# A change to a kernel

A Trainium2 kernel in Tile. Each change is traced through the code before it is run; then its result is given, and at the end why.

## The inputs

From the reference program:

~~~python
D_MODEL = 2048
BATCH = 1
SEQ = 256
DEPTH = 1
D_MIX = D_MODEL
D_MLSTM = D_MIX // 2
D_HGRN = D_MIX - D_MLSTM
M_HEADS = 4
M_DV = D_MLSTM // M_HEADS
M_DQK = M_DV // 2
H_HEADS = 8
H_DH = D_HGRN // H_HEADS
CONV_W = 4
CHUNK = 64
D_FF = int(math.ceil(8 * D_MODEL / 3 / 256)) * 256
N_MOD = 6
EPS = 1e-5
DEEPNORM_ALPHA = (2 * DEPTH) ** 0.25
DEEPNORM_BETA = (8 * DEPTH) ** -0.25
IN_COLS = (2 * M_HEADS * M_DQK,
           D_MLSTM,
           D_MLSTM,
           M_HEADS,
           M_HEADS,
           D_HGRN,
           D_HGRN,
           D_HGRN,
           D_HGRN)
D_IN = sum(IN_COLS)
SPLIT_IDX = tuple(int(s) for s in np.cumsum(IN_COLS)[:-1])
kernel_name = "hymba_mlstm_hgrn2_deepnorm_adaln"
_first_inputs = setup_inputs
_narrow_inputs = setup_inputs
~~~

The reference program's inputs, by name, type and shape:

~~~text
x: float32 [1, 256, 2048]
c: float32 [1, 2048]
w_mod: float32 [1, 2048, 12288]
b_mod: float32 [1, 12288]
w_in: float32 [1, 2048, 7176]
conv_w: float32 [1, 4, 1024]
conv_b: float32 [1, 1024]
b_igate: float32 [1, 4]
b_fgate: float32 [1, 4]
mlstm_norm_w: float32 [1, 1024]
hgrn_norm_w: float32 [1, 1024]
lb_logits: float32 [1, 1024]
w_out: float32 [1, 2048, 2048]
ln1_g: float32 [1, 2048]
ln1_b: float32 [1, 2048]
w_gate: float32 [1, 2048, 5632]
w_up: float32 [1, 2048, 5632]
w_down: float32 [1, 5632, 2048]
ln2_g: float32 [1, 2048]
ln2_b: float32 [1, 2048]
~~~

## The kernel

This version passes the check below.

~~~python
import concourse.bass as bass
from concourse import mybir
F32 = mybir.dt.float32
F32R = mybir.dt.float32r
U8 = mybir.dt.uint8
AF = mybir.ActivationFunctionType
ALU = mybir.AluOpType
P = 128
T = 256
D = 2048
KT = D // P
DFF = 5632
FB = DFF // P
ALPHA = 2.0 ** 0.25
EPS = 1e-5
TINY = 2.0**-63
LOGMAX = 43.5
LEVELS = (2, 4, 8, 16, 32)
SECT = {"fq": 3080, "qk": 0, "i": 5128, "g": 6152, "v": 1024, "o": 2048}
ORDER = ("qk", "g", "i", "v")
def stages(*ends):
    out, done = [], {}
    for names, end in ends:
        for n in names.split():
            for i in range(1 if n == "fq" else 2):
                out.append((n, i, done.get((n, i), 0), end))
                done[n, i] = end
    return out
STAGES = stages(("fq qk g i v", 4), ("qk g i v", 8), ("fq qk g i v", 16), ("o", 16))
LAG = 0
FIRST = 34
MIX = (("qk g i", "first"), ("v", "second"), ("o", "p last n"))
NATIVE = ((), ())
PRI = dict(w=400, e=0, m=-200, c=2500)
SKEW = 14
PK = {}
_at = 0
for _n, _w in (("bmod", 96), ("cw", 32), ("cb", 8), ("mn", 8), ("hn", 8), ("lb", 8), ("l1g", 16), ("l1b", 16), ("l2g", 16), ("l2b", 16), ("big", 1), ("bfg", 1), ("c", 16)):
    PK[_n] = (_at, _at + _w)
    _at += _w
NPK = _at
NCST = 320
NMK = 384
PE_SECT = ()
DVE_SECT = ()
RATE = (0.45, 0.4, 0.5)
CFG = dict(big=10, med=10, wr=4, mr=2, wh=5, wl=5, s5=4, t=3, cm=2)
def win_plan():
    plan = []
    def cols(s, i, k0, n):
        c0 = SECT[s] + 512 * i
        for k in range(k0, k0 + n, 4):
            if s in "iv":
                plan.extend([(k, 2, c0, 512), (k + 2, 2, c0, 512)])
            else:
                plan.extend([(k, 4, c0, 256), (k, 4, c0 + 256, 256)])
    for s, i, k0, k1 in STAGES:
        if s == "fq":
            for k in range(k0, k1):
                for c in range(2):
                    plan.append((k, 1, SECT["fq"] + 1024 * c, 1024))
        else:
            cols(s, i, k0, k1 - k0)
    return plan
def build(nc, tc, d):
    from contextlib import ExitStack
    with ExitStack() as ctx:
        cst = ctx.enter_context(tc.tile_pool(name="cst", bufs=1))
        wr = ctx.enter_context(tc.tile_pool(name="wr", bufs=CFG["wr"]))
        wh = ctx.enter_context(tc.tile_pool(name="wh", bufs=CFG["wh"]))
        wl = ctx.enter_context(tc.tile_pool(name="wl", bufs=CFG["wl"]))
        mr = ctx.enter_context(tc.tile_pool(name="mr", bufs=CFG["mr"]))
        big = ctx.enter_context(tc.tile_pool(name="big", bufs=CFG["big"]))
        med = ctx.enter_context(tc.tile_pool(name="med", bufs=CFG["med"]))
        sm = ctx.enter_context(tc.tile_pool(name="sm", bufs=2))
        psp = ctx.enter_context(tc.tile_pool(name="psp", bufs=8, space=bass.MemoryType.PSUM))
        cnt = [0]
        def A(dt=F32, n=2048, name="a"):
            cnt[0] += 1
            return big.tile([P, n], dt, tag="a", name=f"{name}{cnt[0]}")
        def M(n=1024, name="m", dt=F32):
            cnt[0] += 1
            return med.tile([P, n], dt, tag="m", name=f"{name}{cnt[0]}")
        def ps():
            cnt[0] += 1
            return psp.tile([P, 512], F32, tag="ps", name=f"ps{cnt[0]}")
        def S(n, tag, p=P, bufs=None, dt=F32):
            cnt[0] += 1
            kw = {} if bufs is None else {"bufs": bufs}
            return sm.tile([p, n], dt, tag=tag, name=f"{tag}{cnt[0]}", **kw)
        sets = {AF.Exp: "natural_log_exp_and_others", AF.Ln: "natural_log_exp_and_others", AF.Silu: "silu_and_others", AF.Sigmoid: "sigmoid_and_others"}
        table = {"set": None, "load": None, "used": []}
        order = mybir.DependencyInfo(mybir.DependencyClass.NoSync, mybir.DependencyReason.DATA)
        def use_set(f):
            if table["set"] == sets[f]:
                return
            load = nc.scalar.preload_act_table_set(sets[f]).ins
            for i in table["used"]:
                tc.add_manual_dep(load, i.name, order, reason="table")
            table.update(set=sets[f], load=load, used=[])
        def act(out, in_, f, **kw):
            if f in sets:
                use_set(f)
            i = nc.scalar.activation(out, in_, f, **kw).ins
            if f in sets:
                tc.add_manual_dep(i, table["load"].name, order, reason="table")
                table["used"].append(i)
            return i
        tt = nc.vector.tensor_tensor
        ts = nc.vector.tensor_scalar
        stt = nc.vector.scalar_tensor_tensor
        mm = nc.tensor.matmul
        cb = cst.tile([P, D], F32, name="cb")
        nc.sync.dma_start(cb, d["c"].broadcast_to([P, D]))
        pk = cst.tile([P, NPK], F32, name="pk")
        nc.sync.dma_start(pk, d["pk"])
        kc = cst.tile([P, NCST], F32, name="kc")
        kr = cst.tile([P, 256], F32R, name="kr")
        mk = cst.tile([P, NMK], U8, name="mk")
        def pc(n, i=0, w=1):
            return pk[:, PK[n][0] + i : PK[n][0] + i + w]
        ident = kc[:, 0:128]
        eps = cst.tile([P, 1], F32, name="eps")
        nc.gpsimd.memset(eps, EPS)
        ones = {}
        for n in (128, 256):
            ones[n] = cst.tile([P, P], F32, name=f"ones{n}")
            nc.gpsimd.memset(ones[n], 1.0 / n)
        one = cst.tile([P, P], F32, name="one1")
        nc.gpsimd.memset(one, 1.0)
        for i in range(2):
            o = cb[:, 1024 * i : 1024 * i + 1024]
            act(o, o, AF.Silu)
        init = cst.tile([P, 96], F32, name="init")
        nc.vector.tensor_copy(init, pc("bmod", 0, 96))
        for s in (1, 2, 4, 5):
            ts(init[:, 16 * s : 16 * s + 16], pc("bmod", 16 * s, 16), 1.0, None, ALU.add)
        ca = cst.tile([P, 16], F32, name="ca")
        act(ca, pc("c", 0, 16), AF.Silu)
        modc = cst.tile([P, 96], F32, name="modc")
        def mod(j):
            t = mr.tile([P, D], F32, tag="m", name=f"m{j}")
            nc.sync.dma_start(t, d["wmod"][j])
            table["mod"] = nc.vector.tensor_tensor_reduce(t, t, cb, 1.0, init[:, j : j + 1], ALU.mult, ALU.add, modc[:, j : j + 1]).ins
            yield
        def run(gen):
            for _ in gen:
                pass
        def mod_pe(i, s):
            acc = psp.tile([P, 512], F32, tag="ps", name=f"mp{s}")
            for k in range(KT):
                t = mr.tile([P, 2048], F32, tag="m", name=f"mk{s}_{k}")
                nc.sync.dma_start(t, d["wmk"][KT * i + k])
                for j in range(4):
                    mm(acc[32 * j : 32 * j + 32, :], ca[:, k : k + 1].broadcast_to([P, 32]), t[:, 512 * j : 512 * j + 512], start=k == 0, stop=k == KT - 1, tile_position=(0, 32 * j), skip_group_check=True)
                if k < KT - 1:
                    yield
            row = S(512, "s5", bufs=CFG["s5"])
            act(row, acc, AF.Copy)
            o = ps()
            for j in range(4):
                nc.tensor.transpose(o[:, P * j : P * j + P], row[:, P * j : P * j + P], ident)
            for j in range(4):
                c = slice(16 * s + j, 16 * s + 16, 4)
                tt(modc[:, c], o[:, P * j : P * j + P : 32], init[:, c], ALU.add)
            yield
        def col(s, k):
            return modc[:, 16 * s + k : 16 * s + k + 1]
        def wtile(src, n=2048, cut=1024):
            for a in range(0, n, cut):
                m = min(cut, n - a)
                cnt[0] += 1
                r = wr.tile([P, 1024], F32, tag="w", name=f"wr{cnt[0]}")
                nc.sync.dma_start(r[:, :m], src[a // cut][:, :m])
                h = wh.tile([P, 1024], F32R, tag="h", name=f"wh{cnt[0]}")
                l = wl.tile([P, 1024], F32R, tag="l", name=f"wl{cnt[0]}")
                with tc.high_priority(PRI["w"]):
                    act(h[:, :m], r[:, :m], AF.Copy)
                    tt(l[:, :m], r[:, :m], h[:, :m].bitcast(F32), ALU.subtract)
                yield h, l
        def wraw(src):
            for a in range(2):
                cnt[0] += 1
                r = wr.tile([P, 1024], F32, tag="w", name=f"wr{cnt[0]}")
                nc.sync.dma_start(r, src[a])
                yield r, None
        def gN(bank, w, nk, n, u, k0, first, last):
            for b in range(n // P):
                o = bank[:, b * T : b * T + T]
                for k in range(nk):
                    mm(o, w[:, k * n + b * P : k * n + b * P + P], kt(u, k0 + k), start=first and k == 0 and b == 0, stop=last and k == nk - 1, skip_group_check=True)
        def split(hi, lo, src):
            act(hi, src, AF.Copy)
            tt(lo, src, hi.bitcast(F32), ALU.subtract)
        def pair(n):
            return [A(F32R, name=f"{n}h{i}") for i in range(2)], [A(F32R, name=f"{n}l{i}") for i in range(2)]
        def kt(tiles, k):
            if len(tiles) > 2:
                return tiles[k]
            t = tiles[k // 8]
            return t[:, (k % 8) * T : (k % 8) * T + T]
        def gB(banks, h, l, nk, n, uh, ul, k0, first, last):
            for b in range(n // P):
                o = banks[b // 2][:, (b % 2) * T : (b % 2) * T + T]
                for k in range(nk):
                    wsl = slice(k * n + b * P, k * n + b * P + P)
                    st = first and k == 0 and b % 2 == 0
                    en = last and k == nk - 1
                    mm(o, h[:, wsl], kt(uh, k0 + k), start=st, stop=False, skip_group_check=True)
                    mm(o, h[:, wsl], kt(ul, k0 + k), start=False, stop=False, skip_group_check=True)
                    mm(o, l[:, wsl], kt(uh, k0 + k), start=False, stop=en, skip_group_check=True)
        def gA(banks, h, l, nk, n, uh, ul, k0, first, last):
            for t in range(2):
                o = banks[t][:, :n]
                for k in range(nk):
                    w = slice(k * n, k * n + n)
                    a = kt(uh, k0 + k)[:, t * P : t * P + P]
                    b = kt(ul, k0 + k)[:, t * P : t * P + P]
                    mm(o, a, h[:, w], start=first and k == 0, stop=False, skip_group_check=True)
                    mm(o, a, l[:, w], start=False, stop=False, skip_group_check=True)
                    mm(o, b, h[:, w], start=False, stop=last and k == nk - 1, skip_group_check=True)
        uh, ul = pair("u")
        xt = {}
        def make_u(k):
            u = S(T, "t", bufs=CFG["t"])
            if k % 4 == 0:
                xt["t"] = M(name="xT")
                nc.sync.dma_start(xt["t"], d["x"][k // 4])
            act(u, xt["t"][:, (k % 4) * T : (k % 4) * T + T], AF.Identity, scale=col(1, k), bias=col(0, k))
            split(kt(uh, k), kt(ul, k), u)
        acc = {"q": A(name="q"), "f": A(name="f"), "i": A(name="i"), "g": A(name="g"), "qk": A(name="qk"), "v": A(name="v")}
        def evac(g, s, i, b):
            if s == "fq":
                o = acc["q" if i < 4 else "f"][:, (i % 4) * 512 : (i % 4) * 512 + 512]
            elif s in "iv":
                o = acc[s][:, i[1] * 1024 + i[0] * 512 : i[1] * 1024 + i[0] * 512 + 512]
            else:
                o = acc[s][:, i * 512 : i * 512 + 512]
            with tc.high_priority(PRI["e"]):
                if g == 0:
                    act(o, b, AF.Copy)
                else:
                    tt(o, b, o, ALU.add)
        wi = [0]
        def next_win():
            i = wi[0]
            wi[0] += 1
            return wtile(d["win"][i])
        lbt = S(32, "lbt", bufs=1)
        lb, oml = lbt[:, 16:24], lbt[:, 24:32]
        def lower_bound():
            e, pr = lbt[:, 0:8], lbt[:, 8:16]
            tt(e, pc("lb", 0, 8), pc("lb", 0, 8), ALU.subtract)
            act(e, e, AF.Exp)
            nc.vector.reciprocal(pr, e)
            tt(pr, pr, e, ALU.mult)
            tt(lb, pr, pr, ALU.subtract)
            ts(oml, lb, -1.0, 1.0, ALU.mult, ALU.add)
        todo = [k for k in range(KT) for _ in range(3)]
        def prep(n):
            while len(todo) > 3 * (KT - n):
                k = todo.pop(0)
                w = len(todo) % 3
                if w == 2:
                    run(mod(16 + k))
                elif w == 1:
                    run(mod(k))
                else:
                    make_u(k)
        def fq_part(k0, k1):
            banks = [ps() for _ in range(8)]
            for k in range(k0, k1):
                prep(k + 1)
                if k == 3:
                    nc.sync.dma_start(kc, d["kc"])
                    mf = M(NMK, name="mf")
                    nc.sync.dma_start(mf, d["mk"])
                    nc.vector.tensor_copy(mk, mf)
                    act(kr[:, 0:P], ident, AF.Copy)
                    act(kr[:, P:], kc[:, 192:320], AF.Copy)
                for c, (h, l) in enumerate(next_win()):
                    gB(banks[4 * c : 4 * c + 4], h, l, 1, 1024, uh, ul, k, k == k0, k == k1 - 1)
                    yield
            if k1 == KT:
                next(ga)
            for i in range(8):
                evac(k0, "fq", i, banks[i])
        def tile_part(s, i, k0, k1):
            banks = [ps(), ps()]
            prep(k1)
            for k in range(k0, k1, 4):
                for c, (h, l) in enumerate(next_win()):
                    if s in "iv":
                        gA(banks, h, l, 2, 512, uh, ul, k + 2 * c, k == k0 and c == 0, k == k1 - 4 and c == 1)
                    else:
                        gB(banks[c : c + 1], h, l, 4, 256, uh, ul, k, k == k0, k == k1 - 4)
                    yield
            for j in range(2):
                evac(k0, s, (i, j) if s in "iv" else 2 * i + j, banks[j])
        def part(s, i, k0, k1):
            return fq_part(k0, k1) if s == "fq" else tile_part(s, i, k0, k1)
        def work(st):
            return sum((k1 - k0) * (4 if s == "fq" else 1) for s, i, k0, k1 in st)
        gt = {}
        def gates():
            raw = M(576, name="wg")
            nc.sync.dma_start(raw, d["wg"])
            h = wh.tile([P, 1024], F32R, tag="h", name="wgh")[:, :576]
            l = wl.tile([P, 1024], F32R, tag="l", name="wgl")[:, :576]
            with tc.high_priority(PRI["w"]):
                split(h, l, raw)
            o = psp.tile([P, 512], F32, tag="ps", name="gps")
            for k in range(KT):
                w = slice(36 * k, 36 * k + 36)
                mm(o[:36, :T], h[:, w], kt(uh, k), start=k == 0, stop=False, skip_group_check=True)
                mm(o[:36, :T], h[:, w], kt(ul, k), start=False, stop=False, skip_group_check=True)
                mm(o[:36, :T], l[:, w], kt(uh, k), start=False, stop=k == KT - 1, skip_group_check=True)
            yield
            r0, r1 = M(name="grow")[:4], M(name="grow")[:4]
            row = lambda i: (r0 if i < 4 else r1)[:, (i % 4) * T : (i % 4) * T + T]
            act(row(0), o[:4, :T], AF.Identity, bias=pc("big")[:4])
            act(row(1), o[32:36, :T], AF.Identity, bias=pc("bfg")[32:36])
            act(row(2), row(1), AF.Abs)
            act(row(2), row(2), AF.Exp, scale=-1.0)
            act(row(2), row(2), AF.Ln, bias=1.0)
            stt(row(1), row(1), 0.0, row(2), ALU.min, ALU.subtract)
            nc.gpsimd.memset(row(3), 1.0)
            nc.vector.tensor_tensor_scan(row(4), row(3), row(1), 0.0, ALU.mult, ALU.add)
            tt(row(0), row(0), row(4), ALU.subtract)
            nc.vector.tensor_tensor_scan(row(5), row(3), row(0), 0.0, ALU.mult, ALU.max)
            tt(row(4), row(4), row(5), ALU.add)
            ts(row(6), row(5), -1.0, None, ALU.mult)
            ts(row(4), row(4), -LOGMAX, None, ALU.max)
            act(row(7), row(4), AF.Exp, scale=-1.0)
            yield
            o = ps()
            for t in range(2):
                nc.tensor.transpose(o[:, 4 * t : 4 * t + 4], row(0)[:, t * P : t * P + P], ident[:4, :4])
            a = S(8, "acol", bufs=1)
            act(a, o[:, :8], AF.Copy)
            gt["a"], gt["rows"] = a, r1[:, 2 * T : 4 * T]
            yield
        ga = gates()
        nf = max(n for n, st in enumerate(STAGES) if st[0] == "fq")
        head, tail = STAGES[: nf + 1], STAGES[nf + 1 :]
        start = work(head[:1])
        total = work(head) - LAG * 4
        done = 0
        for st in head:
            gen = part(*st)
            unit = work([st]) / (2 * (st[3] - st[2]) if st[0] == "fq" else (st[3] - st[2]) // 2)
            for _ in gen:
                done += unit
                if done > start:
                    prep(min(KT, head[0][3] + (KT - head[0][3]) * (done - start) / (total - start)))
            if done == start:
                lower_bound()
        def v3(t, h=8):
            return t.rearrange("p (h t) -> p h t", h=h)
        yy = {}
        def hgrn(hf):
            W = 1024
            hs = slice(hf * W, hf * W + W)
            q, f, gg, iv = acc["q"][:, hs], acc["f"][:, hs], acc["g"][:, hs], acc["i"]
            kk = M(name="kk")
            heads = [(4 * hf + h, slice(h * T, h * T + T)) for h in range(4)]
            act(q, q, AF.Silu)
            act(kk, f, AF.Sigmoid, scale=-1.0)
            for g, sl in heads:
                act(kk[:, sl], kk[:, sl], AF.Copy, scale=oml[:, g : g + 1])
            yield
            act(f, f, AF.Sigmoid)
            for g, sl in heads:
                act(f[:, sl], f[:, sl], AF.Identity, scale=oml[:, g : g + 1], bias=lb[:, g : g + 1])
            yield
            cm = S(512, "cm", bufs=CFG["cm"])
            def blocks(l, r):
                o = ps()
                for i in range(8):
                    for j in range(2):
                        c = slice(i * P + 64 * j, i * P + 64 * j + 64)
                        mm(o[64 * j : 64 * j + 64, 64 * i : 64 * i + 64], l[:, c], r[:, c], start=True, stop=True, tile_position=(0, 64 * j), skip_group_check=True)
                return o.rearrange("p (i t) -> p i t", t=64)
            def bc(ap):
                return ap.rearrange("p (o t) -> p o t", o=1).broadcast_to([P, 8, 64])
            c3 = cm.rearrange("p (i t) -> p i t", t=64)
            tt(c3, blocks(kk, q), bc(kc[:, 128:192]), ALU.mult)
            G = q
            tt(G, q, f, ALU.mult)
            AT = A4 = None
            for li, c in enumerate((1, 2, 4, 8, 16, 32, 64)):
                if c in (16, 32):
                    b3 = blocks(kk, G)
                    for a in range(0, P, 2 * c):
                        w = a % 64 + c
                        act(c3[a : a + c, :, w : w + c], b3[a : a + c, :, w : w + c], AF.Copy)
                elif c < 64:
                    nc.vector.copy_predicated(c3, bc(mk[:, 64 * li : 64 * li + 64]), blocks(kk, G))
                else:
                    o = ps()
                    for i in range(8):
                        a = i * P
                        mm(o[0:64, 64 * i : 64 * i + 64], kk[:, a : a + 64], G[:, a + 64 : a + 128], start=True, stop=True, skip_group_check=True)
                    for e in range(2):
                        act(A4[e][0:64, :, 0:3:2, 64:128], o[0:64, T * e : T * e + T].rearrange("p (h s t) -> p h s t", h=2, s=2), AF.Copy)
                n = W // (2 * c)
                d3 = f.rearrange("p (n two c) -> p n two c", two=2, c=c)[:, :, :, 0]
                k4 = kk.rearrange("p (n two c) -> p n two c", two=2, c=c)
                g4 = G.rearrange("p (n two c) -> p n two c", two=2, c=c)
                tt(k4[:, :, 0, :], k4[:, :, 0, :], d3[:, :, 1:2].broadcast_to([P, n, c]), ALU.mult)
                tt(g4[:, :, 1, :], g4[:, :, 1, :], d3[:, :, 0:1].broadcast_to([P, n, c]), ALU.mult)
                if c < 64:
                    tt(d3[:, :, 0], d3[:, :, 0], d3[:, :, 1], ALU.mult)
                yield
                if c == 32:
                    AT = [M(768, name="AT") for _ in range(2)]
                    A4 = [t.rearrange("p (h s t) -> p h s t", h=2, s=3) for t in AT]
                    c4 = cm.rearrange("p (g h s t) -> p g h s t", g=2, h=2, s=2)
                    for e in range(2):
                        nc.gpsimd.memset(AT[e], 0.0)
                        for j in range(2):
                            pr = slice(64 * j, 64 * j + 64)
                            act(A4[e][pr, :, 0:3:2, 64 * j : 64 * j + 64], c4[pr, e], AF.Copy)
            o = ps()
            for i in range(4):
                a = i * T
                mm(o[:, P * i : P * i + P], kk[:, a : a + P], G[:, a + P : a + T], start=True, stop=True, skip_group_check=True)
            for e in range(2):
                act(A4[e][:, :, 1, :], o[:, T * e : T * e + T].rearrange("p (h t) -> p h t", h=2), AF.Copy)
            yield
            for hp in range(2):
                o = ps()
                for j in range(2):
                    h = 2 * hp + j
                    vc = (4 * hf + h) * P
                    mm(o[:, j * T : j * T + T], iv[:, vc : vc + P], AT[hp][:, j * 384 : j * 384 + 256], start=j == 0, stop=False, skip_group_check=True)
                    mm(o[:, j * T + P : j * T + T], iv[:, 1024 + vc : 1024 + vc + P], AT[hp][:, j * 384 + 256 : j * 384 + 384], start=False, stop=True, skip_group_check=True)
                sq = S(512, "s5", bufs=CFG["s5"])
                act(sq, o, AF.Square)
                m = ps()
                mm(m, ones[128], sq, start=True, stop=True)
                rs = S(512, "s5", bufs=CFG["s5"])
                act(rs, m, AF.Ln, bias=eps)
                act(rs, rs, AF.Exp, scale=-0.5)
                tt(rs, o, rs, ALU.mult)
                for j in range(2):
                    h = 2 * hp + j
                    stt(q[:, h * T : h * T + T], rs[:, j * T : j * T + T], pc("hn", 4 * hf + h), gg[:, h * T : h * T + T], ALU.mult, ALU.mult)
                yield
        def conv():
            x = acc["qk"]
            for b in range(8):
                o = b * T
                y = S(T, "t", bufs=CFG["t"])
                act(y, x[:, o : o + T], AF.Identity, scale=pc("cw", 24 + b), bias=pc("cb", b))
                for j in (2, 1, 0):
                    s = 3 - j
                    stt(y[:, s:], x[:, o : o + T - s], pc("cw", 8 * j + b), y[:, s:], ALU.mult, ALU.add)
                act(x[:, o : o + T], y, AF.Silu)
                if b % 2:
                    yield
        def mlstm_p():
            qk = acc["qk"]
            gt["pr"] = [M(768, name="pr") for _ in range(2)]
            for h in range(4):
                q = qk[:, h * T : h * T + T]
                k = qk[:, 1024 + h * T : 1024 + h * T + T]
                pr = gt["pr"][h // 2][:, 384 * (h % 2) : 384 * (h % 2) + 384]
                bm = ps()
                mm(bm[:, :T], ident[:4, h : h + 1].broadcast_to([4, P]), gt["rows"][:, :T], start=True, stop=False, skip_group_check=True)
                mm(bm[:, T : T + P], ident[:4, h : h + 1].broadcast_to([4, P]), gt["rows"][:, P:T], start=False, stop=False, skip_group_check=True)
                mm(bm[:, 0:P], kr[:, 0:P], kr[:, P:], start=False, stop=False, skip_group_check=True)
                mm(bm[:, T : T + P], kr[:, 0:P], kr[:, P:], start=False, stop=True, skip_group_check=True)
                act(pr[:, 0:T], bm[:, 0:T], AF.Exp, bias=gt["a"][:, h : h + 1])
                act(pr[:, T:], bm[:, T : T + P], AF.Exp, bias=gt["a"][:, 4 + h : 5 + h])
                s = ps()
                mm(s[:, 0:T], k[:, 0:P], q, start=True, stop=True, skip_group_check=True)
                mm(s[:, T : T + P], k[:, P:T], q[:, P:T], start=True, stop=True, skip_group_check=True)
                stt(pr, s[:, :384], P ** -0.5, pr, ALU.mult, ALU.mult)
                yield
        def b2(ap):
            return ap.rearrange("p (o t) -> p o t", o=1).broadcast_to([P, 2, T])
        def d3(t):
            return t.rearrange("p (o t) -> p o t", o=2)
        def mlstm_n():
            gt["hm"] = acc["qk"]
            v8 = V.rearrange("p (n c) -> p n c", c=256)
            vs = S(8, "vs", bufs=1)
            for i in range(2):
                for n in (2 * i, 2 * i + 1, 4 + 2 * i, 5 + 2 * i):
                    act(v8[:, n], v8[:, n], AF.Copy, accum_out=vs[:, n : n + 1])
                    ts(vs[:, n : n + 1], vs[:, n : n + 1], -1.0 / 256, None, ALU.mult)
                    act(v8[:, n], v8[:, n], AF.Identity, bias=vs[:, n : n + 1])
                yield
            for h in range(4):
                pr = gt["pr"][h // 2][:, 384 * (h % 2) : 384 * (h % 2) + 384]
                hh = gt["hm"][:, 512 * h : 512 * h + 512]
                dn = ps()
                mm(dn[:, 0:T], one, pr[:, 0:T], start=True, stop=False, skip_group_check=True)
                mm(dn[:, P:T], one, pr[:, T : T + P], start=False, stop=True, skip_group_check=True)
                mm(dn[:, T:], ident[:4, h : h + 1].broadcast_to([4, P]), gt["rows"][:, T:], start=False, stop=True, skip_group_check=True)
                nm = ps()
                for j in range(2):
                    c = h * T + j * P
                    mm(nm[:, j * T : j * T + T], V[:, c : c + P], pr[:, 0:T], start=j == 0, stop=False, skip_group_check=True)
                    mm(nm[:, j * T + P : j * T + T], V[:, 1024 + c : 1024 + c + P], pr[:, T : T + P], start=False, stop=True, skip_group_check=True)
                em = S(512, "s5", bufs=CFG["s5"])
                ld, r2 = em[:, :T], em[:, T:]
                act(r2, dn[:, 0:T], AF.Abs)
                stt(r2, r2, TINY, dn[:, T:], ALU.max, ALU.max)
                act(ld, r2, AF.Ln)
                act(r2, ld, AF.Exp, scale=-2.0)
                sq = S(512, "s5", bufs=CFG["s5"])
                act(sq, nm, AF.Square)
                yield
                mm(dn[:, :T], ones[256], sq[:, :T], start=True, stop=False, skip_group_check=True)
                mm(dn[:, :T], ones[256], sq[:, T:], start=False, stop=True, skip_group_check=True)
                tt(r2, dn[:, :T], r2, ALU.mult)
                act(r2, r2, AF.Ln, bias=eps)
                stt(ld, ld, 2.0, r2, ALU.mult, ALU.add)
                act(ld, ld, AF.Exp, scale=-0.5)
                tt(d3(hh), d3(nm), b2(ld), ALU.mult)
                yield
        def hgrn_f():
            yy["h1"], yy["l1"] = A(F32R, name="yh"), A(F32R, name="yl")
            for i in range(0, 2048, 512):
                split(yy["h1"][:, i : i + 512], yy["l1"][:, i : i + 512], acc["q"][:, i : i + 512])
        def mlstm_f():
            yy["h0"], yy["l0"] = A(F32R, name="yh"), A(F32R, name="yl")
            for b in range(8):
                o = slice(b * T, b * T + T)
                stt(gt["hm"][:, o], gt["hm"][:, o], pc("mn", b), O[:, o], ALU.mult, ALU.mult)
                if b % 2:
                    o = slice(b * T - T, b * T + T)
                    split(yy["h0"][:, o], yy["l0"][:, o], gt["hm"][:, o])
        def step(gen):
            return next(gen, 0) is None
        from itertools import chain
        gt["x"] = 0
        order2 = list(range(32, 48)) + [j + k for k in range(KT) for j in (64, 48)]
        modq = (None for j in order2[:FIRST] for _ in mod(j))
        credit = [0.0]
        def mods_some(a):
            credit[0] += a
            while credit[0] >= 1:
                credit[0] -= 1
                next(modq, 0)
        def both(a, b):
            for _ in a:
                yield
                next(b, 0)
                yield
            yield from b
        ha, hb = hgrn(0), hgrn(1)
        def first():
            next(ha)
            yield
            next(ha)
            yield
            next(ga)
            yield
            next(hb)
            yield
            next(ha)
            yield
            next(hb)
            yield
            next(ga)
            yield
            for i in range(8):
                if i < 7:
                    next(ha)
                    yield
                next(hb)
                yield
        def second():
            yield from conv()
            act(acc["g"], acc["g"], AF.Silu)
            yield
        def last():
            for _ in chain(ha, hb):
                yield
        gens = {"first": (first(), 22), "second": (second(), 5), "last": (last(), 4), "p": (mlstm_p(), 4), "n": (mlstm_n(), 10)}
        PLAN = [(a.split(), chain(*[gens[x][0] for x in b.split()]), sum(gens[x][1] for x in b.split())) for a, b in MIX]
        V = acc["v"]
        for names, gen, n in PLAN:
            sts = [st for st in tail if st[0] in names]
            if names == ["o"]:
                acc["o"] = A(name="o") if "o" not in acc else acc["o"]
            steps = sum((st[3] - st[2]) // 2 for st in sts)
            c = 0.0
            for st in sts:
                for _ in part(*st):
                    c += n / steps
                    while c >= 1:
                        c -= 1
                        step(gen)
                    mods_some(RATE[1 if names == ["o"] else 0])
            run(gen)
        O = acc["o"]
        if sum(map(len, NATIVE)) < 8:
            hgrn_f()
        act(O, O, AF.Sigmoid)
        use_set(AF.Exp)
        mlstm_f()
        xt2 = [A(name="z") for _ in range(2)]
        z = xt2
        for t in range(2):
            nc.sync.dma_start(z[t], d["xr"][t])
        def bcast(s):
            o = A(name="bc")
            for c in range(4):
                bank = ps()
                for j in range(4):
                    nc.tensor.transpose(bank[:, P * j : P * j + P], col(s, 4 * c + j).broadcast_to([P, P]), ident)
                act(o[:, 512 * c : 512 * c + 512], bank, AF.Copy)
            return o
        def w1(src, spare=False):
            cnt[0] += 1
            r = wr.tile([P, 1024], F32, tag="w", name=f"wr{cnt[0]}")
            table["load_w"] = nc.sync.dma_start(r, src).ins
            if spare:
                h, l = M(name="mh", dt=F32R), M(name="ml", dt=F32R)
            else:
                h = wh.tile([P, 1024], F32R, tag="h", name=f"wh{cnt[0]}")
                l = wl.tile([P, 1024], F32R, tag="l", name=f"wl{cnt[0]}")
            with tc.high_priority(PRI["w"]):
                act(h, r, AF.Copy)
                table["low"] = tt(l, r, h.bitcast(F32), ALU.subtract).ins
            return h, l
        def three(banks, h, l, a, b, first, last):
            for i, o in enumerate(banks):
                w = slice(512 * i, 512 * i + 512)
                mm(o, a, h[:, w], start=first, stop=False, skip_group_check=True)
                mm(o, b, h[:, w], start=False, stop=False, skip_group_check=True)
            for i, o in enumerate(banks):
                w = slice(512 * i, 512 * i + 512)
                mm(o, a, l[:, w], start=False, stop=last, skip_group_check=True)
        st = [S(24, f"st{t}", bufs=1) for t in range(2)]
        def resid(t, c, bank, gate, scale):
            w = slice(512 * c, 512 * c + 512)
            m = S(512, "s5", bufs=CFG["s5"])
            tt(m, bank, gate[:, w], ALU.mult)
            if scale is None:
                tt(z[t][:, w], z[t][:, w], m, ALU.add)
            else:
                stt(z[t][:, w], z[t][:, w], scale, m, ALU.mult, ALU.add)
        def stat(t, c):
            nc.vector.bn_stats(st[t][:, 6 * c : 6 * c + 6], z[t][:, 512 * c : 512 * c + 512])
        def norm(t):
            mv = S(4, f"mv{t}", bufs=1)
            nc.vector.bn_aggr(mv[:, 0:2], st[t])
            act(mv[:, 2:3], mv[:, 1:2], AF.Ln, bias=eps)
            table["var"] = act(mv[:, 3:4], mv[:, 2:3], AF.Exp, scale=-0.5)
            return mv[:, 0:1], mv[:, 3:4]
        G1 = bcast(2)
        yh = [yy["h0"], yy["h1"]]
        yl = [yy["l0"], yy["l1"]]
        def half(tiles, k, t):
            return tiles[k // 8][:, (k % 8) * T + t * P : (k % 8) * T + t * P + P]
        sc = cst.tile([P, 32], F32, name="sc")
        Ac, Bc = sc[:, 0:16], sc[:, 16:32]
        banks = {}
        for part in (1, 0):
            for c in range(4):
                if part:
                    banks[c] = [ps(), ps()]
                tiles = []
                skew = part == 0 and c == 3
                for p in range(4):
                    tiles.append(w1(d["wo"][16 * (1 - part) + 4 * c + p]))
                    if part or c < 3:
                        mods_some(RATE[2])
                    if not skew:
                        for t in range(2):
                            for j in range(2):
                                k = 8 * part + 2 * p + j
                                w = slice(512 * j, 512 * j + 512)
                                three([banks[c][t]], tiles[-1][0][:, w], tiles[-1][1][:, w], half(yh, k, t), half(yl, k, t), part == 1 and k == 8, part == 0 and k == 7)
                if skew:
                    for t in range(2):
                        for p in range(4):
                            for j in range(2):
                                k = 2 * p + j
                                w = slice(512 * j, 512 * j + 512)
                                three([banks[c][t]], tiles[p][0][:, w], tiles[p][1][:, w], half(yh, k, t), half(yl, k, t), False, k == 7)
                if part == 0:
                    for t in range(2):
                        with tc.high_priority(PRI["c"] - 500 * t):
                            resid(t, c, banks[c][t], G1, ALPHA)
                            stat(t, c)
        run(modq)
        late = order2[FIRST:]
        def some(n):
            for _ in range(n):
                if late:
                    run(mod(late.pop(0)))
                    after(table["mod"], normed[1])
        def affine1(c):
            w = slice(4 * c, 4 * c + 4)
            tt(Ac[:, w], pc("l1g", 4 * c, 4), modc[:, 64 + 4 * c : 68 + 4 * c], ALU.mult)
            tt(Bc[:, w], pc("l1b", 4 * c, 4), modc[:, 64 + 4 * c : 68 + 4 * c], ALU.mult)
            tt(Bc[:, w], Bc[:, w], modc[:, 48 + 4 * c : 52 + 4 * c], ALU.add)
        with tc.high_priority(PRI["c"] + 500):
            affine1(0)
            affine1(1)
        u2h = [M(name="u2h", dt=F32R) for _ in range(4)]
        u2l = [M(name="u2l", dt=F32R) for _ in range(4)]
        def u2(tiles, k, t):
            return tiles[k // 4][:, (k % 4) * T + t * P : (k % 4) * T + t * P + P]
        def norm1(t):
            mu, rs = norm(t)
            for c in range(4):
                w = slice(512 * c, 512 * c + 512)
                table["norm"] = ts(z[t][:, w], z[t][:, w], mu, rs, ALU.subtract, ALU.mult).ins
        def after(i, first):
            tc.add_manual_dep(i, first.name, order, reason="late")
        zt = {}
        def turn(t, c):
            bank = ps()
            for j in range(4):
                nc.tensor.transpose(bank[:, P * j : P * j + P], z[t][:, 512 * c + P * j : 512 * c + P * j + P], ident)
            if c < 2:
                zt[t, c] = bank
                return
            if t == 0:
                zt[c] = M(name="zt")
            zt[t, c] = zt[c][:, 512 * t : 512 * t + 512]
            act(zt[t, c], bank, AF.Copy)
        def make_u2(t, c):
            u = S(512, "s5", bufs=CFG["s5"])
            for j in range(4):
                k = 4 * c + j
                w = slice(P * j, P * j + P)
                act(u[:, w], zt[t, c][:, w], AF.Identity, scale=Ac[:, k : k + 1], bias=Bc[:, k : k + 1])
            def part(x):
                return x[c].rearrange("p (k t) -> p k t", t=T)[:, :, t * P : t * P + P]
            u3 = u.rearrange("p (k t) -> p k t", t=P)
            act(part(u2h), u3, AF.Copy)
            tt(part(u2l), u3, part(u2h).bitcast(F32), ALU.subtract)
        NG = DFF // 512
        hid = {}
        rows = {}
        def spill(name):
            o = A(name="bc")
            i = nc.sync.dma_start(o, d[name].broadcast_to([P, D])).ins
            after(i, table["load_w"])
            return o
        def swi(g, t, gate, up):
            s = S(512, "s5", bufs=CFG["s5"])
            act(s, gate, AF.Silu)
            tt(s, s, up, ALU.mult)
            rows[g, t] = s
        def flip(g):
            hd = A(F32R, name="hid")
            hid[g] = hd
            for b in range(2):
                bank = ps()
                for t in range(2):
                    for j in range(2):
                        nc.tensor.transpose(bank[:, j * T + t * P : j * T + t * P + P], rows[g, t][:, (2 * b + j) * P : (2 * b + j) * P + P], ident)
                w = slice(512 * b, 512 * b + 512)
                split(hd[:, w], hd[:, 1024 + 512 * b : 1536 + 512 * b], bank)
        def hslice(k, t, lo):
            a = 1024 * lo + (k % 4) * T + t * P
            return hid[k // 4][:, a : a + P]
        def ffn_in(gs):
            bk = {(g, t, i): ps() for t in range(2) for g in gs for i in range(2)}
            held = {}
            def block(k, t):
                for g in gs:
                    h, l = held[k, g]
                    three([bk[g, t, 0], bk[g, t, 1]], h, l, u2(u2h, k, t), u2(u2l, k, t), k == 0, k == KT - 1)
            return bk, held, block
        with tc.high_priority(PRI["c"]):
            norm1(0)
            for c in range(4):
                turn(0, c)
                if c < 2:
                    make_u2(0, c)
        normed = [table["norm"]]
        with tc.high_priority(PRI["c"] - 500):
            norm1(1)
        normed.append(table["norm"])
        use_set(AF.Silu)
        tc.add_manual_dep(table["load"], table["var"].name, order, reason="table")
        bk, held, block = ffn_in((0, 1))
        for k in range(2):
            for g in range(2):
                held[k, g] = w1(d["wf"][g * KT + k])
                if k or g:
                    after(table["low"], normed[0])
            block(k, 0)
        with tc.high_priority(PRI["c"] - 500):
            for c in range(4):
                turn(1, c)
                if c < 2:
                    make_u2(1, c)
        for k in range(2):
            block(k, 1)
        for k in range(2, KT):
            for g in range(2):
                held[k, g] = w1(d["wf"][g * KT + k])
            for t in range(2):
                block(k, t)
            some(2)
            for c in (2, 3):
                if k == 4 * c - 4:
                    some(max(0, len(late) - 8 * (3 - c)))
                    affine1(c)
                    make_u2(0, c)
                    make_u2(1, c)
        pend = []
        for g in range(2):
            for t in range(2):
                swi(g, t, bk[g, t, 0], bk[g, t, 1])
            pend.append(g)
        Ag, Ab = spill("l1g"), spill("l1b")
        def affine(t, c):
            w = slice(512 * c, 512 * c + 512)
            after(stt(z[t][:, w], z[t][:, w], ALPHA, Ag[:, w], ALU.mult, ALU.mult).ins, table["low"])
            stt(z[t][:, w], Ab[:, w], ALPHA, z[t][:, w], ALU.mult, ALU.add)
        mods = list(range(80, 96))
        fix = [(t, c) for t in range(2) for c in range(4)]
        def up_to(gs):
            for g in gs:
                bk, held, block = ffn_in((g,))
                for k in range(KT):
                    held[k, g] = w1(d["wf"][g * KT + k])
                    for t in range(2):
                        block(k, t)
                    if k == 2:
                        while pend:
                            flip(pend.pop(0))
                    if k % 4 == 3 and mods:
                        run(mod(mods.pop(0)))
                    if k % 8 == 7 and fix:
                        affine(*fix.pop(0))
                for t in range(2):
                    swi(g, t, bk[g, t, 0], bk[g, t, 1])
                pend.append(g)
        def down(k0, k1, G, last):
            for c in range(4):
                bk = [ps(), ps()]
                held = {}
                skew = SKEW if last and c == 3 else 0
                def pair(k, t):
                    for j in range(2):
                        w = slice(512 * j, 512 * j + 512)
                        three([bk[t]], held[k][0][:, w], held[k][1][:, w], hslice(k + j, t, 0), hslice(k + j, t, 1), k + j == k0, k + j == k1 - 1)
                for k in range(k0, k1, 2):
                    held[k] = w1(d["wd"][22 * c + k // 2], k >= k1 - skew and (k - k1) % 4 == 0)
                    if k < k1 - skew:
                        for t in range(2):
                            pair(k, t)
                    if k == k0 + 4:
                        while pend:
                            flip(pend.pop(0))
                for t in range(2):
                    for k in range(k1 - skew, k1, 2):
                        pair(k, t)
                    with tc.high_priority(PRI["c"] if last and c == 3 else 0):
                        resid(t, c, bk[t], G, None)
                        if last:
                            stat(t, c)
                    if last and c == 3:
                        finish(t)
        def finish(t):
            mu, rs = norm(t)
            for c in range(4):
                w = slice(512 * c, 512 * c + 512)
                stt(z[t][:, w], z[t][:, w], mu, Lg[:, w], ALU.subtract, ALU.mult)
                stt(z[t][:, w], z[t][:, w], rs, Lb[:, w], ALU.mult, ALU.add)
                nc.sync.dma_start(d["out"][t][:, w], z[t][:, w])
        up_to(range(2, 6))
        G2 = bcast(5)
        down(0, 24, G2, False)
        up_to(range(6, NG))
        use_set(AF.Exp)
        Lg, Lb = spill("l2g"), spill("l2b")
        down(24, 44, G2, True)
def lay(x, c, w_mod, b_mod, w_in, conv_w, conv_b, b_igate, b_fgate, mlstm_norm_w, hgrn_norm_w, lb_logits, w_out, ln1_g, ln1_b, w_gate, w_up, w_down, ln2_g, ln2_b):
    import numpy as np
    def tile(w, k0, nk, c0, n):
        return w[k0 * P : (k0 + nk) * P, c0 : c0 + n].reshape(nk, P, n).transpose(1, 0, 2).reshape(P, nk * n)
    def cols(v):
        return v.reshape(-1, P).T
    def few(v, at):
        return np.concatenate([np.zeros((at, 1), np.float32), v.reshape(-1, 1), np.zeros((P - at - v.size, 1), np.float32)])
    wm, wi, wo, wg, wu, wd = w_mod[0], w_in[0], w_out[0], w_gate[0], w_up[0], w_down[0]
    a = {}
    a["c"] = c.reshape(1, D)
    a["wmod"] = np.ascontiguousarray(wm.T).reshape(96, P, D)
    a["wmk"] = np.concatenate([wm[:, s * D : s * D + D].reshape(KT, P, D) for s in PE_SECT] or [wm[:1, :1].reshape(1, 1, 1)])
    a["x"] = x[0].T.reshape(4, 4, P, T).transpose(0, 2, 1, 3).reshape(4, P, 1024)
    a["pk"] = np.concatenate(
        [cols(b_mod), cols(conv_w), cols(conv_b), cols(mlstm_norm_w), cols(hgrn_norm_w), cols(lb_logits), cols(ln1_g), cols(ln1_b), cols(ln2_g), cols(ln2_b), few(b_igate, 0), few(b_fgate, 32), cols(c)],
        axis=1,
    )
    pl = win_plan()
    a["win"] = np.stack([np.concatenate([tile(wi, *p), tile(wi, *q)], axis=1) for p, q in zip(pl[::2], pl[1::2])])
    z = np.zeros((D, 28), np.float32)
    a["wg"] = tile(np.concatenate([wi[:, 3072:3076], z, wi[:, 3076:3080]], axis=1), 0, KT, 0, 36)
    a["wo"] = np.stack([tile(wo, 8 * part + 2 * p, 2, 512 * i, 512) for part in (1, 0) for i in range(4) for p in range(4)])
    a["wf"] = np.stack([np.concatenate([tile(wg, k, 1, 512 * g, 512), tile(wu, k, 1, 512 * g, 512)], axis=1) for g in range(DFF // 512) for k in range(KT)])
    a["wd"] = np.stack([tile(wd, k, 2, 512 * c, 512) for c in range(4) for k in range(0, FB, 2)])
    a["xr"] = x[0].reshape(2, P, D)
    for n, v in (("l1g", ln1_g), ("l1b", ln1_b), ("l2g", ln2_g), ("l2b", ln2_b)):
        a[n] = v.reshape(1, D)
    kc = np.zeros((P, NCST), np.float32)
    s = np.arange(P)
    kc[:, 0:128] = np.eye(P)
    kc[:, 128:192] = (s[:, None] % 64) == np.arange(64)[None, :]
    kc[:, 192:320] = np.where(s[:, None] <= s[None, :], 0.0, -1e30)
    a["kc"] = kc
    mk = np.zeros((P, NMK), np.float32)
    for i, cc in enumerate((1, 2, 4, 8, 16, 32)):
        ss, t = (s % 64)[:, None], np.arange(64)[None, :]
        mk[:, 64 * i : 64 * i + 64] = (ss // (2 * cc) == t // (2 * cc)) & (ss % (2 * cc) < cc) & (t % (2 * cc) >= cc)
    a["mk"] = mk
    for k in ("win",):
        a[k] = a[k].reshape(-1, P, 2, 1024).transpose(0, 2, 1, 3)
    return {k: np.ascontiguousarray(v) for k, v in a.items()}
def kernel(**inputs):
    import numpy as np
    import concourse.bacc as bacc
    import concourse.tile as tile
    from concourse.bass_utils import run_bass_kernel_spmd as run
    arrays = lay(**{k: np.asarray(v) for k, v in inputs.items()})
    nc = bacc.Bacc("TRN2", target_bir_lowering=False, num_devices=1, dynamic_dma_scratch_size=1024)
    d = {k: nc.dram_tensor(f"in_{k}", v.shape, mybir.dt.from_np(v.dtype), kind="ExternalInput").ap() for k, v in arrays.items()}
    d["out"] = nc.dram_tensor("out_0", (2, P, D), F32, kind="ExternalOutput").ap()
    with tile.TileContext(nc) as tc:
        build(nc, tc, d)
    r = run(nc, [{f"in_{k}": v for k, v in arrays.items()}], core_ids=[0])
    o = r.results[0]["out_0"]
    return np.ascontiguousarray(o.reshape(1, T, D))
~~~

## The check

Each version is built for the chip and then run in the instruction-level simulator with its race detector on. The run must end, and the outputs must be finite and agree with the reference within bounds. A version can fail by a data race, a semaphore race, a deadlock, NaN or inf, wrong values, a read of memory that it has not written, or a refusal by the build. The simulator fills memory that was never written with NaN and refuses most reads of bytes that still belong to an earlier tile. Tile gives a tile its slot at its first write; tiles of one tag take their slots in the order in which the code first writes them, while other ready work may be reordered; a deadlock over slots is found when the kernel is built.

## Change 1, to the kernel above

~~~diff
--- before.py
+++ after.py
@@ -43,7 +43,7 @@
 NMK = 384
 PE_SECT = ()
 DVE_SECT = ()
-RATE = (0.45, 0.4, 0.5)
+RATE = (0.45, 0.4, 0.6)
 CFG = dict(big=10, med=10, wr=4, mr=2, wh=5, wl=5, s5=4, t=3, cm=2)
 def win_plan():
     plan = []
@@ -746,10 +746,16 @@
             i = nc.sync.dma_start(o, d[name].broadcast_to([P, D])).ins
             after(i, table["load_w"])
             return o
-        def swi(g, t, gate, up):
+        def swi(g, t, gate, up, kept=None):
             s = S(512, "s5", bufs=CFG["s5"])
-            act(s, gate, AF.Silu)
-            tt(s, s, up, ALU.mult)
+            if kept is None:
+                act(s, gate, AF.Silu)
+                tt(s, s, up, ALU.mult)
+            else:
+                tt(s, gate, kept[0], ALU.add)
+                act(s, s, AF.Silu)
+                tt(kept[1], up, kept[1], ALU.add)
+                tt(s, s, kept[1], ALU.mult)
             rows[g, t] = s
         def flip(g):
             hd = A(F32R, name="hid")
@@ -764,13 +770,13 @@
         def hslice(k, t, lo):
             a = 1024 * lo + (k % 4) * T + t * P
             return hid[k // 4][:, a : a + P]
-        def ffn_in(gs):
+        def ffn_in(gs, k0=0, k1=KT):
             bk = {(g, t, i): ps() for t in range(2) for g in gs for i in range(2)}
             held = {}
             def block(k, t):
                 for g in gs:
                     h, l = held[k, g]
-                    three([bk[g, t, 0], bk[g, t, 1]], h, l, u2(u2h, k, t), u2(u2l, k, t), k == 0, k == KT - 1)
+                    three([bk[g, t, 0], bk[g, t, 1]], h, l, u2(u2h, k, t), u2(u2l, k, t), k == k0, k == k1 - 1)
             return bk, held, block
         with tc.high_priority(PRI["c"]):
             norm1(0)
@@ -798,12 +804,39 @@
                     make_u2(1, c)
         for k in range(2):
             block(k, 1)
-        for k in range(2, KT):
-            for g in range(2):
+        def load(gs, k):
+            for g in gs:
                 held[k, g] = w1(d["wf"][g * KT + k])
+        def skewed(gs, k0):
+            for t in range(2):
+                for k in (k0, k0 + 1):
+                    if t == 0:
+                        load(gs, k)
+                    block(k, t)
+                yield t
+        kept = {(g, t): A(name="kept")[:, 0:2048] if t == 0 else None for g in range(2) for t in range(2)}
+        for g in range(2):
+            o = kept[g, 0]
+            for t in range(2):
+                kept[g, t] = (o[:, 1024 * t : 1024 * t + 512], o[:, 1024 * t + 512 : 1024 * t + 1024])
+        for k in range(2, 6):
+            load((0, 1), k)
             for t in range(2):
                 block(k, t)
-            some(2)
+            some(1)
+        for t in skewed((0, 1), 6):
+            for g in range(2):
+                for i in range(2):
+                    act(kept[g, t][i], bk[g, t, i], AF.Copy)
+            some(1)
+        bk, held, block = ffn_in((2, 3))
+        for _ in skewed((2, 3), 0):
+            some(1)
+        for k in range(2, 14):
+            load((2, 3), k)
+            for t in range(2):
+                block(k, t)
+            some(1)
             for c in (2, 3):
                 if k == 4 * c - 4:
                     some(max(0, len(late) - 8 * (3 - c)))
@@ -811,9 +844,21 @@
                     make_u2(0, c)
                     make_u2(1, c)
         pend = []
+        for t in skewed((2, 3), 14):
+            for g in (2, 3):
+                swi(g, t, bk[g, t, 0], bk[g, t, 1])
+        pend += [2, 3]
         for g in range(2):
+            bk, held, block = ffn_in((g,), 8)
+            for k in range(8, KT):
+                load((g,), k)
+                for t in range(2):
+                    block(k, t)
+                if k == 10:
+                    while pend:
+                        flip(pend.pop(0))
             for t in range(2):
-                swi(g, t, bk[g, t, 0], bk[g, t, 1])
+                swi(g, t, bk[g, t, 0], bk[g, t, 1], kept[g, t])
             pend.append(g)
         Ag, Ab = spill("l1g"), spill("l1b")
         def affine(t, c):
@@ -872,7 +917,7 @@
                 stt(z[t][:, w], z[t][:, w], mu, Lg[:, w], ALU.subtract, ALU.mult)
                 stt(z[t][:, w], z[t][:, w], rs, Lb[:, w], ALU.mult, ALU.add)
                 nc.sync.dma_start(d["out"][t][:, w], z[t][:, w])
-        up_to(range(2, 6))
+        up_to(range(4, 6))
         G2 = bcast(5)
         down(0, 24, G2, False)
         up_to(range(6, NG))
~~~

### Trace

1. The diff, hunk by hunk.
- `RATE[2]` goes from 0.5 to 0.6: pacing of `mods_some` in the `wo` loop.
- `swi` gains `kept`: adds a saved partial (tag "a") to gate and up banks, writes an "s5" tile.
- `ffn_in` gains `k0`, `k1`: start and stop flags move.
- The first FFN block is rewritten: `load`, `skewed`, two `kept` tiles of tag "a". Groups 0, 1 run k 0..7 and are saved; groups 2, 3 run k 0..15; groups 0, 1 then run k 8..15.
- `pend` handling: groups 2, 3 are flipped at k == 10 of group 0, group 0 at k == 10 of group 1.
- `up_to(range(2, 6))` becomes `up_to(range(4, 6))`.

2. RATE. The `wo` loop calls `mods_some` 16 times in part 1 and 12 times in part 0, so about 16.8 mods instead of 14. `run(modq)` drains the rest before `affine1(0)`. Only pacing changes.

3. Does late binding in `load` and `skewed` reach the wrong dictionary? Both read `held` and `block` from `build`. Each `skewed` generator is exhausted before `bk, held, block = ffn_in(...)` rebinds them. The names `held` in `up_to` and `down` are their own locals. The right tiles are used.

4. Are the `u2h`/`u2l` parts written before use? Groups 0, 1 read k up to 7, tiles 0 and 1, made before by `make_u2(t, 0)` and `make_u2(t, 1)`. Groups 2, 3 make c = 2 at k = 4 and c = 3 at k = 8, and read them from k = 8 and k = 12. `late` starts with 14 entries (rows 64+k, 48+k for k = 9..15). `some(1)` has run 4 + 2 + 2 + 3 = 11 times by k = 4 and 14 times by k = 7. `affine1(2)` needs the columns up to k = 11, the first 6 entries; `affine1(3)` needs all 14. Both are satisfied.

5. Weight slots. `skewed` holds two k for two groups: 4 high and 4 low tiles, against `wh=5`, `wl=5`. The third k is loaded only after block(k, 1) of the earlier ones in code. It fits, as the opening k = 0, 1 pattern does with the same 4.

6. Accumulation flags. Groups 0, 1 start with `k == k0` = 0 and never carry a stop at k = 7. By the Trainium skill's PSUM page `last_mm` has no observable effect, and a synchronised read in the middle of a group is allowed. `ffn_in((g,), 8)` starts at k = 8, clears its bits and overwrites; the earlier half comes from `kept`. The additions in `swi` each take one PSUM input and one SBUF input, which is legal. PSUM demand: 8 banks of groups 0, 1 are copied out, t = 0 first, before groups 2, 3 need them. No cycle.

7. "s5" slots. The four rows of groups 2, 3 fill `s5=4`. The next "s5" writer is `swi(0, ...)`, after the flips at k == 10. It closes.

8. Last hunk. `up_to` does more than matmuls: it runs `if k % 4 == 3 and mods` and `if k % 8 == 7 and fix`. Per group that is 4 mods and 2 affines. Are the counts still enough? `mods` has 16 entries, 80..95; `fix` has 8. Before, four groups gave 16 and 8 exactly. Now groups 4, 5 give 8 mods (80..87) and 4 affines, (0,0)..(0,3). The rewritten block for groups 0, 1 calls neither. Columns 88..95 and affines (1,0)..(1,3) fall into `up_to(range(6, NG))`, after `G2 = bcast(5)` and `down(0, 24, G2, False)`.

9. Consequence for data: `bcast(5)` reads `col(5, 8..15)`, `modc[:, 88:96]`, whose only writers are mods 88..95, later in code. That is a read of bytes never written. Also `resid(1, c, ...)` would add to `z[1]` before `affine(1, c)` scales it, giving wrong values for rows of t = 1.

10. Consequence for slots. `Ag` and `Ab` keep readers in the four late affines, so they are alive through `down(0, 24)`. Tag "a" has `big=10`. Count at the end of `up_to(range(4, 6))`: `z[0]`, `z[1]` = 2; `Ag`, `Ab` = 4; `hid[2]`, `hid[3]`, `hid[0]`, `hid[1]`, `hid[4]` = 9. The `kept` tiles are released after `swi(0)` and `swi(1)`; the `y` tiles and G1 are released after `wo`. `G2` takes the tenth. `hid[5]` is still pending: it is flipped inside `down` at c = 0, `k == k0 + 4`, and is the eleventh.

11. Can some tile be released so that `hid[5]` gets its slot?
- `Ag`, `Ab`: need `affine(1, c)`, which rewrites `z[1]` after `resid(1, c)`, which needs bank c complete to k = 23. k = 20..23 read `hid[5]`. A cycle.
- `G2`: read by every `resid`, the same cycle.
- `z`: live to the end.
- `hid[0..4]`: need the matmuls of c = 3. Could these run ahead of c = 0's completion? Each c holds 2 PSUM banks that only `resid` frees, and `flip(5)` holds a bank because its `split` cannot write `hd`. c = 0, 1, 2 take 6, plus at least 1, leaving at most 1 for c = 3, which needs 2. Weight tiles stop it earlier: c = 0 keeps its k = 20 and k = 22 tiles, c = 1 two more, c = 2 two more, six against `wh=5`.
So nothing can be released and the wait is circular on every order.

12. Check of the count against the passing code: there all 8 affines precede `bcast(5)`, so `Ag` and `Ab` are gone and `down` holds z 2 + hid 6 + G2 1 = 9 of 10. The two extra live tiles make 11, which agrees with the finding.

13. Ranking. Three faults follow from the shortened `up_to`: the slot cycle on tag "a", the unwritten `modc[:, 88:96]`, and the misordered affine. The slot cycle is certain and is found when the kernel is built, before any simulated read of `modc`. The forecast is a deadlock over the slots of `big`, with `hid[5]` waiting for a slot while `Ag` and `Ab` wait behind `down`.

Verdict before the run: it deadlocks (chance of passing: 2 in 100).

### Result

The version deadlocked.

~~~text
DeadlockException: Deadlock detected!
Tile hid554_7117 (needed by I-7123, InstActivation from kernel.py::104) is waiting for a slot of tag 'a' of pool 'big' (bufs=10); all of that tag's slots are held by bc492_6374, bc493_6376, bc544_7036, hid462_6071, hid465_6086, hid482_6259, hid501_6436, hid526_6765, z300_4240, z301_4241.
Tile wh597_7726 (needed by I-7728, InstActivation from kernel.py::104) is waiting for a slot of tag 'h' of pool 'wh' (bufs=5); all of that tag's slots are held by wh564_7260, wh565_7278, wh580_7484, wh581_7502, wh596_7708.
Tile wr605_7804 (needed by I-7805, InstDMACopy from kernel.py::621) is waiting for a slot of tag 'w' of pool 'wr' (bufs=4); all of that tag's slots are held by wr597_7724, wr602_7750, wr603_7768, wr604_7786.
If the tiles on a line above must be live at the same time, raise bufs= for their tag or give some of them another tag.
  line 978, in kernel: with tile.TileContext(nc) as tc:
~~~

## Trying a fix

Steps 8, 10 and 11 found it: `hid554` is `hid[5]`, and the ten holders are `z`, `Ag`/`Ab` (`bc492`, `bc493`), `G2` (`bc544`) and five `hid` tiles. Two `up_to` groups must supply all 16 mods and 8 affines before `bcast(5)`; doubling both cadences there does.

~~~diff
--- before.py
+++ after.py
@@ -878,7 +878,7 @@
                         while pend:
                             flip(pend.pop(0))
-                    if k % 4 == 3 and mods:
+                    if k % 2 == 1 and mods:
                         run(mod(mods.pop(0)))
-                    if k % 8 == 7 and fix:
+                    if k % 4 == 3 and fix:
                         affine(*fix.pop(0))
                 for t in range(2):
~~~

Each of groups 4 and 5 now runs 8 mods and 4 affines, so 80..95 and all eight affines precede `bcast(5)` and `down`. `Ag` and `Ab` then retire, leaving 2 `z`, 6 `hid` and `G2`: 9 of 10 slots. The unwritten columns and the late scaling of `z[1]` go too. The denser mods still recycle `mr=2` independently. The remaining risk is a fault in the new skewed blocks that the deadlock hid; their bank, "s5" and weight counts appear to close. Chance of passing: 90 in 100.

The patched version passed the check.

The run confirms that the build ends and the check passes; the patched version was not run on a chip. The patch cures the fault and keeps the whole change, giving up only the wider spacing. "Two `up_to` groups must supply all 16 mods" is too strong: with the list defined earlier, the loop over groups 0 and 1 could run some. Nor must the affines precede `bcast(5)`: before `down` is early enough. The two edits were not tested apart; the slot cycle turns on the affines.

## Why change 1 failed

The deciding rule is that a tile takes its slot at its first write, as the check states, and that a slot becomes free only when the last access of its tile is done. If every slot of a tag is held by a tile whose last access depends on the work that waits for a slot, the circle is closed.

Before the change, four groups at two affines each emptied `fix` before `G2` was made, so `Ag` and `Ab` had no reader behind `down`.

On a chip. The build stops while the instructions are being ordered, so no program exists and nothing reaches a chip.

The trace in hindsight. The forecast was right. Steps 8, 10 and 11 decided it, and the holders they list are those in the message. Step 11's weight count also matches: `wh` is held by two, two and one tiles, and the one waiting would be the sixth. Step 2 is wrong in its count, without effect on the verdict: the 48 calls of `mods_some` before the `wo` loop give a credit of 20.8 and run 20 of the 34 entries of `modq`, so the `wo` loop runs the other 14 at either rate, sooner at 0.6, and `run(modq)` finds none left.

The deadlock left both faults of step 9 unrun: `bcast(5)` reading `modc[:, 88:96]` before its writers, and `resid(1, c, ...)` ahead of the affine.

To carry over. When a change takes iterations away from a loop that also pops work from side lists such as `mods` and `fix`, recount how many entries are done before the next consumer, and which tiles stay live until the leftovers run.
